# A change to a kernel

A Trainium2 kernel in Tile. Each change is traced through the code before it is run; then its result is given, and at the end why.

## The inputs

From the reference program:

~~~python
D_MODEL = 1024
BATCH = 1
SEQ = 256
DEPTH = 2
F32 = jnp.float32
GRID_W = 64
CTX_LEN = 256
N_BRANCH = 4
MIX_W = 512
HEAD_DIM = 64
RMS_EPS = 1e-6
HY_BANDS = 16
HY_EMB = 1 + 2 * HY_BANDS
HY_FFN = 64
HY_DECAY_TARGET = 1e-2
HY_SHORT_PCT = 0.3
HY_LONG_PCT = 1.5
RW_HEADS = MIX_W // HEAD_DIM
RW_DECAY_RANK = 64
RW_A_RANK = 64
RW_G_RANK = 128
RW_DECAY_SCALE = 0.606531
RW_GN_EPS = 64e-5
RW_SPLITS = (MIX_W, MIX_W, MIX_W, RW_DECAY_RANK, RW_DECAY_RANK, RW_A_RANK, RW_A_RANK, RW_G_RANK)
RW_IN = sum(RW_SPLITS)
S5_GROUP = 16
S5_GROUPS = MIX_W // S5_GROUP
S5_STATE = 64
S5_DT_MIN = 1e-3
S5_DT_MAX = 1e-1
GLA_HEADS = 4
GLA_DK = MIX_W // 2
GLA_DV = MIX_W
GLA_HK = GLA_DK // GLA_HEADS
GLA_HV = GLA_DV // GLA_HEADS
GLA_GATE_RANK = 16
GLA_GATE_NORM = 16.0
GLA_CHUNK = 64
GLA_SPLITS = (GLA_DK, GLA_DK, GLA_DV, GLA_DV, GLA_GATE_RANK, GLA_GATE_RANK)
GLA_IN = sum(GLA_SPLITS)
D_FF = 2816
N_EXPERTS = 8
TOP_K = 2
D_FF_EXPERT = 3584
MOE_BLOCK = 128
N_MOE = DEPTH // 2
~~~

The reference program's inputs, by name, type and shape:

~~~text
x: float32 [1, 256, 1024]
c: float32 [1, 1024]
ctx: float32 [1, 256, 1024]
c_ctx: float32 [1024]
ada_w: float32 [2, 1024, 6144]
ada_b: float32 [2, 6144]
norm_mix_g: float32 [2, 1024]
norm_ffn_g: float32 [2, 1024]
w_in: float32 [2, 1024, 9632]
hy_conv_w: float32 [2, 3, 1536]
hy_conv_b: float32 [2, 1536]
hy_f_w1: float32 [2, 33, 64]
hy_f_b1: float32 [2, 64]
hy_f_w2: float32 [2, 64, 64]
hy_f_b2: float32 [2, 64]
hy_f_w3: float32 [2, 64, 1024]
hy_f_b3: float32 [2, 1024]
hy_bias: float32 [2, 512]
rw_mu: float32 [2, 2, 1920]
rw_w0: float32 [2, 2, 512]
rw_w_up: float32 [2, 2, 64, 512]
rw_a0: float32 [2, 2, 512]
rw_a_up: float32 [2, 2, 64, 512]
rw_g_up: float32 [2, 128, 512]
rw_k_k: float32 [2, 512]
rw_k_a: float32 [2, 512]
rw_r_k: float32 [2, 8, 64]
rw_ln_g: float32 [2, 512]
rw_ln_b: float32 [2, 512]
s5_a_re: float32 [2, 2, 32, 64]
s5_a_im: float32 [2, 2, 32, 64]
s5_log_dt: float32 [2, 2, 32]
s5_b_re: float32 [2, 32, 64, 16]
s5_b_im: float32 [2, 32, 64, 16]
s5_c_re: float32 [2, 32, 16, 64]
s5_c_im: float32 [2, 32, 16, 64]
s5_d: float32 [2, 512]
s5_glu_w: float32 [2, 512, 512]
s5_glu_b: float32 [2, 512]
gla_gate_up: float32 [2, 2, 16, 256]
gla_gate_b: float32 [2, 2, 256]
gla_norm_g: float32 [2, 128]
w_branch: float32 [2, 4, 512, 1024]
w_out: float32 [2, 1024, 1024]
ffn_w1: float32 [1, 1024, 2816]
ffn_w3: float32 [1, 1024, 2816]
ffn_w2: float32 [1, 2816, 1024]
moe_router_w: float32 [1, 1024, 8]
moe_router_b: float32 [1, 8]
moe_w1: float32 [1, 8, 1024, 3584]
moe_w3: float32 [1, 8, 1024, 3584]
moe_w2: float32 [1, 8, 3584, 1024]
final_norm_g: float32 [1024]
~~~

## The kernel

This version passes the check below. Parts that the changes do not touch are left out, as marked.

~~~python
import math
from contextlib import ExitStack
import numpy as np
import concourse.bass as bass
import concourse.tile as tile
from concourse import mybir
F32 = mybir.dt.float32
FR = mybir.dt.float32r
I32 = mybir.dt.int32
U32 = mybir.dt.uint32
AF = mybir.ActivationFunctionType
OP = mybir.AluOpType
# ... lines 13 to 15 left out
NL = 2
T = 256
# ... lines 18 to 184 left out
def host_consts():
# ... lines 186 to 197 left out
    bd = np.zeros((128, 128), f)
    bd[:64, :64] = 1
    bd[64:, 64:] = 1
# ... lines 201 to 205 left out
    sl, tl = s2 % 64, t2 % 64
    crf = ((sl <= tl).astype(f) - (sl <= 31).astype(f)) * same / 16
    cuf = (sl <= tl) * same / 16
    crb = ((sl >= tl).astype(f) - (sl >= 32).astype(f)) * same / 16
    cub = (sl >= tl) * same / 16
    lcf = (sl > tl) * same / 16
    lcb = (sl < tl) * same / 16
    c["glac"] = np.concatenate([crf, cuf, crb, cub, lcf, lcb, (sl <= tl) * same, (sl >= tl) * same],
# ... lines 214 to 239 left out
    c["rwc"] = np.concatenate([mf, mb, bd, rst, np.concatenate([J, J], axis=0), lo16, 1 - lo16], axis=1)
    return c
RWC = {"mf": (0, 128), "mb": (128, 128), "bd": (256, 128), "rst": (384, TT), "J": (384 + TT, 64), "lo": (448 + TT, 1), "hi": (449 + TT, 1)}
# ... lines 243 to 247 left out
NB = (dict(ar=3, bkt=3, B_=2, fv=3, sr=3), dict(ar=3, bkt=3, B_=3, fv=3, sr=3))
SB = ({}, dict(ph=2, sc=2, BT=2))
class Trunk:
# ... lines 251 to 255 left out
        self.PS = ctx.enter_context(tc.tile_pool(name="psum", bufs=1, space=PSUM))
        self.banks(mm=(0, 1, 2), mx=(3, 4, 5, 6, 7))
# ... lines 258 to 285 left out
    def ps(self, name):
        r = self.rings[name]
        b = r[0][r[1] % len(r[0])]
        r[1] += 1
        return self.PS.tile([128, 512], F32, name=f"bank{b}", tag=f"bank{b}", bufs=1)
    def mm_ps(self):
        return self.ps("mm")
    def mx_ps(self):
        return self.ps("mx")
    def mm(self, out, lhsT, rhs, start=True, stop=True):
        return self.nc.tensor.matmul(out, lhsT, rhs, start=start, stop=stop, skip_group_check=True)
    def wsplit(self, src, cols=1024, pool=None, hi="a", lo="p", bufs=None):
        pool = pool or self.W
        out = []
        for o in range(0, cols, 512):
# ... lines 301 to 305 left out
            self.split(w[:, 0:n], wh[:, 0:n], wl[:, 0:n], hi, lo)
# ... lines 307 to 310 left out
    def split(self, x, xh, xl, hi="a", lo="p"):
        nc = self.nc
        if hi == "a":
            nc.scalar.activation(xh, x, AF.Copy)
# ... lines 315 to 319 left out
        self.mm(out, wh, xh, start=start, stop=False)
        self.mm(out, wh, xl, start=False, stop=False)
        self.mm(out, wl, xh, start=False, stop=stop)
# ... lines 323 to 327 left out
    def ada(self, l, r, pool, ring="mx", nb=5):
# ... lines 329 to 337 left out
        pp = self.ps(ring)
# ... lines 339 to 351 left out
        mps = self.ps(ring)
# ... lines 353 to 370 left out
    def norm(self, h, g, sc, sh, out, s0=0, lo=None, pool=None):
        nc = self.nc
        with ExitStack() as es:
            pl = es.enter_context(self.tc.tile_pool(name="normp", bufs=1))
            ts = slice(s0 * T, TT)
            ss = self.mx_ps()
# ... lines 377 to 383 left out
            bc = self.mx_ps()
            for t in range(2 * s0, 4):
                self.mm(bc[:, t * 128:t * 128 + 128], rs[:, t:t + 1].to_broadcast([128, 128]), self.ident)
# ... lines 387 to 394 left out
            nc.vector.scalar_tensor_tensor(am, sc, 1.0, g[:, :, None].to_broadcast([128, 8, 2]), op0=OP.add,
                                           op1=OP.mult)
            for k in range(8):
                for s in range(s0, 2):
                    sl = slice(s * T, s * T + T)
                    b = sh[:, k, s:s + 1]
                    if lo is None:
                        x = out[:, k]
                        nc.vector.scalar_tensor_tensor(x, h[s][:, k], am[:, k, s:s + 1], bc[:, sl], op0=OP.mult,
# ... lines 404 to 407 left out
                    nc.vector.scalar_tensor_tensor(x, h[s][:, k], am[:, k, s:s + 1], bc[:, sl], op0=OP.mult,
                                                   op1=OP.mult)
                    nc.scalar.activation(out[:, k, sl], x, AF.Identity, bias=b)
                    nc.vector.scalar_tensor_tensor(lo[:, k, sl], x, b, out[:, k, sl].bitcast(F32), op0=OP.add,
# ... lines 412 to 418 left out
    def shift(self, p, ts, ct, out):
        nc = self.nc
        s0 = ts.start // T
        pv = p.rearrange("p (s t) -> p s t", s=2)[:, s0:ts.stop // T, :]
        ov = out.rearrange("p (s t) -> p s t", t=T)
        mu0, mu1 = self.v("rw_mu", ct), self.v("rw_mu", 15 + ct)
        nc.scalar.activation(ov, pv, AF.Copy, scale=self.rwm[:, ct:ct + 1])
        nc.vector.scalar_tensor_tensor(ov[:, :, 1:T], pv[:, :, 0:T - 1], mu0, ov[:, :, 1:T], op0=OP.mult, op1=OP.add)
        nc.vector.scalar_tensor_tensor(ov[:, :, 0:T - 1], pv[:, :, 1:T], mu1, ov[:, :, 0:T - 1], op0=OP.mult,
                                       op1=OP.add)
    def rwkv(self, l, dst, yo):
        nc, A, tc = self.nc, self.A, self.tc
        last = l == NL - 1
        full = slice(0, TT)
        ots = slice(T, TT) if last else full
        c0 = 2 if last else 0
        cc = range(c0, 4)
        q0, nq = 2 * c0, 8 - 2 * c0
        no = TT - ots.start
        V_, G_ = nc.vector, nc.gpsimd
        self.banks(mm=(0, 1), mx=(2, 3), bx=(4, 5, 6), po=(7,))
        with ExitStack() as es:
# ... lines 441 to 463 left out
            Wt = R.tile([128, 16, 128], F32, name="Wz")
            G_.memset(Wt, 0.0)
            bd = self.rc("bd")
            def pre(i):
# ... lines 468 to 481 left out
                p = self.mx_ps()
                self.mm(p, bd, t_)
# ... lines 484 to 490 left out
            for i in range(4):
                up, kt, vt, rt, nkk = nxt
                ks = R.tile([128, no], F32, name="ksum")
                U = R.tile([128, 2, 8, 2, 64], F32, name="U")
                SG, AR, BKT, BB, FV, PT = [], [], [], [], [], []
                self.phase(f"rw{l}.{i}.up")
                dec = [self.mm_ps() for _ in range(2)]
                rat = [self.ps("bx") for _ in range(2)]
                for z, (pz, x) in enumerate(((dec, twd), (rat, sad))):
                    for d in range(2):
                        self.mm(pz[d], up[64 * d:64 * d + 64, z], x[64 * d:64 * d + 64, :])
                for d in range(2):
# ... lines 503 to 507 left out
                    way = slice(None, None, 1 - 2 * d)
# ... lines 509 to 511 left out
                    if d == 0:
                        G_.memset(PP[:, :, 0:1], 1.0)
                        Pc, Pv, Pt = PP[:, :, 1:65], PP[:, :, 0:64], cv[:, :, 63]
                    else:
                        G_.memset(PP[:, :, 64:65], 1.0)
# ... lines 517 to 527 left out
                    if d == 0:
                        G_.tensor_copy(ks, kd[:, ots])
                    else:
                        G_.tensor_add(ks, ks, kd[:, ots])
# ... lines 532 to 542 left out
                    if q0:
                        G_.tensor_mul(alr[:, 0:q0], ck[:, 0:q0], rv(Pv)[:, 0:q0])
                    al2 = alr[:, q0:].rearrange("p (c z b) t -> p c z b t", z=2, b=2)
                    ar = al2[:, :, 1]
                    two = (lambda x: x.rearrange("p (c b) t -> p c b t", b=2))
                    G_.tensor_mul(al2[:, :, 0], two(ck[:, q0:]), two(rv(Pv)[:, q0:]))
                    V_.tensor_mul(ar, two(rt.rearrange("p (c t) -> p c t", t=64)), two(Pc[:, q0:8]))
                    bkt = R.tile([128, 8, 128], F32, name="bkt", bufs=NB[l]["bkt"])
                    for q in range(2):
                        pt = self.mx_ps()
# ... lines 553 to 556 left out
                        nc.scalar.activation(bkt[:, 4 * q:4 * q + 4, :], pt, AF.Copy)
                    B_ = R.tile([128, 8, 128], F32, name="B_", bufs=NB[l]["B_"])
                    pt = self.mx_ps()
                    for c2 in range(4):
                        nc.tensor.transpose(pt[:, c2 * 128:c2 * 128 + 128], al2[:, c2 - c0, 0] if c2 >= c0 else alr[:, 2 * c2:2 * c2 + 2], self.ident)
                    nc.scalar.activation(B_[:, :, 0:64], pt.rearrange("p (s k) -> p s k", s=8), AF.Copy)
                    fv = R.tile([128, 8, 2, 64], F32, name="fv", bufs=NB[l]["fv"])
                    pt = self.mx_ps()
                    if d == 0:
                        for c2 in range(4):
                            nc.tensor.transpose(pt[:, c2 * 128:c2 * 128 + 128], vt[:, c2 * 128:c2 * 128 + 128],
                                                self.ident)
                        ev, od = 0, 64
                    else:
                        for o in range(2):
                            sl = slice(64 * o, 64 * o + 64)
                            self.mm(pt[sl], self.rc("J")[sl], FV[0][sl, 1 - o:8:2])
                        ev, od = 64, 0
                    ptv = pt.rearrange("p (c h v) -> p c h v", c=4, h=2)
                    nc.scalar.activation(fv[64:128, 0:8:2], ptv[ev:ev + 64], AF.Copy)
                    nc.scalar.activation(fv[0:64, 1:8:2], ptv[od:od + 64], AF.Copy)
                    sr = R.tile([128, nq, 2, 64], F32, name="sr", bufs=NB[l]["sr"])
                    o = 0 if d == 0 else 128
                    mka, mkr = self.rwc[:, o:o + 64], self.rwc[:, o + 64:o + 128]
                    for lo in (0, 2):
                        w = 2 if lo >= c0 else 1
                        pa = [self.mx_ps()[:, 0:256 * w].rearrange("p (c b z t) -> p c b z t", c=2, b=2, z=w)
                              for _ in range(2)]
                        for e in range(2):
                            c2 = lo + e
                            for par in range(2):
                                for h in range(2):
                                    hs = slice(64 * h, 64 * h + 64)
                                    self.mm(pa[h][:, e, par], BK[hs, c2, 2 * par:2 * par + 2, :],
                                            al2[hs, c2 - c0, :, par] if w == 2 else alr[hs, 2 * c2 + par, :])
                        for h in range(2):
                            sl = slice(2 * lo + h, 2 * lo + 4, 2)
                            V_.tensor_mul(U[:, d, sl], pa[h][:, :, :, 0],
                                          mka[:, None, None, :].to_broadcast([128, 2, 2, 64]))
                            if w == 2:
                                V_.tensor_mul(sr[:, 2 * lo + h - q0:2 * lo + 4 - q0:2], pa[h][:, :, :, 1],
                                              mkr[:, None, None, :].to_broadcast([128, 2, 2, 64]))
                    pt = self.mx_ps()
                    ptv = pt.rearrange("p (s v) -> p s v", s=8)
                    for c2 in range(4):
                        for h in range(2):
                            for par in range(2):
                                kr = 64 * (1 - par)
                                self.mm(ptv[64 * par:64 * par + 64, 2 * c2 + h, :],
                                        U[kr:kr + 64, d, 2 * c2 + h, par], fv[kr:kr + 64, 2 * c2 + par, h, :])
                    nc.scalar.activation(B_[:, :, 64:128], ptv, AF.Copy)
                    self.fill(3 if self.early else FQ[l][i][d])
                    SG.append(sr), AR.append(ar), BKT.append(bkt), BB.append(B_), FV.append(fv), PT.append(pt_)
                self.phase(f"rw{l}.{i}.inv")
                bv = R.tile([128, no], F32, name="bv")
                V_.scalar_tensor_tensor(ks, rt, self.v("rw_rk", i), ks, op0=OP.mult, op1=OP.mult)
                p = self.mx_ps()
                self.mm(p[:, ots], bd, ks)
                V_.tensor_mul(bv, p[:, ots], vt[:, ots])
                At = R.tile([128, 1024], F32, name="Ai")
                Xt = R.tile([128, 1024], F32, name="Xi")
                Pt_ = R.tile([128, 1024], F32, name="Pr")
                lo16, hi16 = self.rc("lo"), self.rc("hi")
                Ai = At[:, 0:512].rearrange("p (t s) -> p t s", t=16)
                A16 = At[:, 512:768].rearrange("p (t s) -> p t s", t=16)
                for q in range(4):
                    b = q % 2
                    src = U[32 * q:32 * q + 32, :, :, q // 2, 32 * b:32 * b + 32].rearrange(
# ... lines 625 to 633 stand in the diff
                G_.memset(Xt[:, 0:512], 0.0)
                G_.memset(Xt[:, 0:512:33], 1.0)
                for s in range(15):
                    n, m = 15 - s, s + 1
                    pv = At[:, 768:768 + n * m].rearrange("p (a b) -> p a b", a=n)
                    V_.tensor_mul(pv, A16[:, s + 1:16, s:s + 1].to_broadcast([128, n, m]),
                                  Xi[:, s:s + 1, 0:m].to_broadcast([128, n, m]))
                    V_.tensor_add(Xi[:, s + 1:16, 0:m], Xi[:, s + 1:16, 0:m], pv)
                nc.scalar.activation(X2n, Xi.rearrange("p t s -> p s t")[:, :, None, :].to_broadcast([128, 16, 2, 16]),
                                     AF.Copy)
                V_.tensor_copy(X2[:, :, 1, :], Xi)
                xt = Pt_[:, 0:512].rearrange("p (t e z) -> p t e z", t=16, e=2)
                xn = Pt_[:, 512:1024].rearrange("p (s e z) -> p s e z", s=16, e=2)
                V_.transpose(Pt_[:, 0:512], Xt[:, 0:512])
                V_.transpose(Pt_[:, 512:1024], Xt[:, 512:1024])
                p1, p2 = self.mx_ps(), self.mx_ps()
                V_.memset(p1[:, 0:256], 0.0)
                V_.memset(p2[:, 0:256], 0.0)
                p1v, p2v = [x[:, 0:256].rearrange("p (z t) -> p z t", z=16) for x in (p1, p2)]
                T1 = At[:, 0:256].rearrange("p (z t) -> p z t", z=16)
                for z in range(16):
                    for q in range(4):
                        r16 = slice(32 * q, 32 * q + 16)
                        o = 32 * (q % 2) + 16
                        self.mm(p1v[r16, z], U[r16, z // 8, z % 8, q // 2, o:o + 16], xn[r16, :, 0, z])
                nc.scalar.activation(T1, p1v, AF.Copy)
                for z in range(16):
                    for q in range(4):
                        r16 = slice(32 * q, 32 * q + 16)
                        self.mm(p2v[r16, z], T1[r16, z], xt[r16, :, 1, z])
                for q in range(4):
                    sl = slice(32 * q, 32 * q + 32)
                    wt = Wt[sl, :, sl].rearrange("p z (e t) -> p e t z", e=2)
# ... lines 667 to 672 stand in the diff
                    y = dst()
                self.fill(FQ[l][i][2])
                if i < 3:
                    nxt = pre(i + 1)
                self.phase(f"rw{l}.{i}.fil")
                self.fill(FQ[l][i][5])
                po = self.ps("po")
                EV, GG, ZZ = [], [], []
                self.phase(f"rw{l}.{i}.b0")
                for d in range(2):
                    Ev = R.tile([128, 4, 2, 64], F32, name="Ev", tag="O" if d else "Ev")
                    EV.append(Ev)
                    B_, fv = BB[d], FV[d]
                    for q in range(2):
# ... lines 687 to 709 stand in the diff
                        nc.scalar.activation(fv[0:64, 4 * q:4 * q + 4:2], fvv[0:64], AF.Copy)
                        V_.tensor_copy(fv[64:128, 4 * q + 1:4 * q + 4:2], fvv[64:128])
                for d in range(2):
                    GT = R.tile([128, 8, 128], F32, name="GT", tag=("S1" if d else "S0") if last else "Ai" if d else "Pr")
                    GG.append(GT)
                    Ev, bkt = EV[d], BKT[d]
                    pts = [self.ps("bx") for _ in range(2)]
                    for pt in pts:
# ... lines 718 to 745 stand in the diff
                    pts = [self.ps("bx") for _ in range(2)]
                    for c2 in cc:
                        for h in range(2):
                            for par in range(2):
                                o = 64 * par
                                self.mm(pts[par][64 * h:64 * h + 64, c2 * 64:c2 * 64 + 64],
                                        Ev[o:o + 64, c2, h], sr[o:o + 64, 2 * c2 + h - q0, par, :])
                    for par in range(2):
                        V_.tensor_add(re[:, par:nq:2],
                                      pts[par][:, c0 * 64:256].rearrange("p (c t) -> p c t", t=64),
                                      ar[:, :, par])
                    for c in range(q0, 8):
                        for h in range(2):
                            self.mm(po[64 * h:64 * h + 64, 64 * c:64 * c + 64], fv[:, c, h, :],
                                    sr[:, 2 * (c // 2) + h - q0, c % 2, :], start=(d == 0 and c == q0), stop=False)
# ... lines 761 to 767 stand in the diff
                O = R.tile([128, TT], F32, name="O")
                nc.scalar.activation(O[:, ots], po[:, ots], AF.Copy)
                pm = self.ps("bx")
                self.mm(pm[:, ots], bd, O[:, ots])
                V_.scalar_tensor_tensor(O[:, ots], pm[:, ots], -1.0 / 64, O[:, ots], op0=OP.mult, op1=OP.add)
                sq = R.tile([128, TT], F32, name="gsq", tag="Ev")
                nc.scalar.activation(sq[:, ots], O[:, ots], AF.Square)
                pm = self.ps("bx")
                self.mm(pm[:, ots], bd, sq[:, ots])
                nc.scalar.activation(sq[:, ots], pm[:, ots], AF.Sqrt, bias=self.eps[:, 1:2], scale=1.0 / 64)
                V_.reciprocal(sq[:, ots], sq[:, ots])
                V_.scalar_tensor_tensor(O[:, ots], O[:, ots], self.v("rw_lng", i), sq[:, ots], op0=OP.mult,
                                        op1=OP.mult)
                V_.scalar_tensor_tensor(O[:, ots], O[:, ots], self.v("rw_lnb", i), bv, op0=OP.add, op1=OP.add)
                pg = self.ps("bx")
                self.mm(pg[:, ots], up[:, 2], sgd)
                V_.tensor_mul(y[:, i, ots.start - yo:TT - yo], O[:, ots], pg[:, ots])
        self.banks(mm=(0, 1, 2), mx=(3, 4, 5, 6, 7))
        return y
    def gla(self, l, dst, yo):
        nc, A, tc = self.nc, self.A, self.tc
        last = l == NL - 1
        full, lat = slice(0, TT), slice(T, TT)
        ots = lat if last else full
        t0 = 2 if last else 0
        tts = range(t0, 4)
        nt = 4 - t0
        y = dst()
        with ExitStack() as es:
            R = es.enter_context(tc.tile_pool(name="gl1", bufs=1))
            R2 = es.enter_context(tc.tile_pool(name="gl2", bufs=2))
            cst = R.tile([128, 1024], F32, name="glac")
            nc.scalar.dma_start(cst, A["glac"])
            gup = R.tile([33, 512], F32, name="glaup")
            nc.scalar.dma_start(gup, A["gla_up"][l])
            ngh = R.tile([128, 1], F32, name="glangh")
            nc.vector.tensor_scalar(ngh, self.v("gla_ng"), 0.5, None, op0=OP.mult)
            def perm(x):
                return x[:, lat].rearrange("p (r c) -> p c r", r=4)
            def evac(o, p, scale=1.0, s0=0):
                if s0 == 0:
                    nc.scalar.activation(o[:, 0:T], p[:, 0:T], AF.Copy, scale=scale)
                nc.scalar.activation(o[:, lat].rearrange("p (c r) -> p c r", r=4), perm(p), AF.Copy, scale=scale)
            gdT = R.tile([33, TT], F32, name="gdT")
            p = self.proj(l, "glagd", full, lo="v")
            evac(gdT[0:32], p[0:32])
            nc.gpsimd.memset(gdT[32:33, :], 1.0)
            lg = R.tile([128, 4, 512], F32, name="lg")
            ex = R.tile([128, 4, 512], F32, name="lge")
            for t in range(4):
                p = self.mx_ps()
                self.mm(p, gdT[:, t * 128:t * 128 + 128], gup)
# ... lines 820 to 829 left out
            for i in range(2):
                p = self.proj(l, f"glaq{i}", ots, lo="v")
                evac(qt[:, i], p, 0.125, 1 if last else 0)
            vt = R.tile([128, 4, 512], F32, name="gv")
            for i in range(4):
# ... lines 835 to 837 left out
                p = self.mx_ps()
                for t in range(4):
                    nc.tensor.transpose(p[:, t * 128:t * 128 + 128], vf[:, t * 128:t * 128 + 128], self.ident)
                nc.scalar.activation(vt[:, :, i * 128:i * 128 + 128], p.rearrange("p (t f) -> p t f", t=4), AF.Copy)
            kT = R.tile([128, 4, 2, 128], F32, name="gkT")
            for i in range(2):
                p = self.mx_ps()
                for t in range(4):
                    nc.tensor.transpose(p[:, t * 128:t * 128 + 128], kt[:, i, t * 128:t * 128 + 128], self.ident)
                nc.scalar.activation(kT[:, :, i, :], p.rearrange("p (t d) -> p t d", t=4), AF.Copy)
            kL = R.tile([128, 4, 2, 256], F32, name="gkL")
            for t in range(4):
                p = self.mx_ps()
# ... lines 851 to 854 left out
                nc.vector.tensor_mul(kL[:, t], kL[:, t],
                                     kT[:, t].rearrange("p i f -> p (i f)")[:, None, :].to_broadcast([128, 2, 256]))
# ... lines 857 to 862 left out
            for i in range(2):
                EE, QQ, SS, KK = [], [], [], []
                for d in range(2):
                    E = R2.tile([128, 4, 2, 128], F32, name="gE", bufs=2)
                    En = R2.tile([128, 4, 128], F32, name="gEn", bufs=1)
                    for q in range(2):
                        p = self.mx_ps()
# ... lines 870 to 872 left out
                        pv = p.rearrange("p (t b f) -> p t b f", t=2, b=2)
                        nc.scalar.activation(E[:, 2 * q:2 * q + 2], pv, AF.Exp)
                        nc.scalar.activation(En[:, 2 * q:2 * q + 2], pv[:, :, 0, :], AF.Exp, scale=-1.0)
                    qq = R2.tile([128, 4, 2, 128], F32, name="gqq", bufs=2)
                    kk = R2.tile([128, 4, 128], F32, name="gkk", bufs=2)
                    nc.vector.tensor_mul(qq[:, t0:4], E[:, t0:4],
                                         qt[:, i].rearrange("p (t f) -> p t f", t=4)[:, t0:4, None, :].to_broadcast(
# ... lines 880 to 884 left out
                    for par in range(2):
                        p = self.mx_ps()
                        o = 64 * par
# ... lines 888 to 894 left out
                    for n in range(7):
                        c, cn = order[n], order[n + 1]
                        u = pu[c % 2][:, (c // 2) * 128:(c // 2) * 128 + 128]
                        if n == 0:
                            nc.vector.tensor_copy(S[:, cn], u)
                        else:
                            lastcol = 64 * (c % 2) + (63 if d == 0 else 0)
                            nc.vector.scalar_tensor_tensor(S[:, cn], S[:, c], E[:, c // 2, 1, lastcol:lastcol + 1], u,
                                                           op0=OP.mult, op1=OP.add)
                    QQ.append(qq), SS.append(S), KK.append(kk)
                for h in range(2):
                    o = 64 * h
                    for d in range(2):
                        p = self.mx_ps()
# ... lines 909 to 911 left out
                        nc.vector.copy_predicated(scz[h, d][:, t0:4],
                                                  msk[:, None, :].to_broadcast([128, nt, 128]),
# ... lines 914 to 916 left out
                    po = self.mx_ps()
                    for t in tts:
                        tgt = po[:, t * 128:t * 128 + 128]
                        self.mm(tgt, sc[:, t, :], vt[:, t, (2 * i + h) * 128:(2 * i + h) * 128 + 128], start=True,
                                stop=False)
                        for par in range(2):
                            c = 2 * t + par
                            for d in range(2):
                                if c == (0 if d == 0 else 3):
                                    continue
                                self.mm(tgt[64 * par:64 * par + 64], QQ[d][o:o + 64, t, 1, 64 * par:64 * par + 64],
                                        SS[d][o:o + 64, c, :], start=False, stop=(d == 1))
                    nc.scalar.activation(Ot[:, t0:4, 2 * i + h, :], po.rearrange("p (t f) -> p t f", t=4)[:, t0:4],
                                         AF.Copy)
# ... lines 931 to 943 left out
            nc.vector.tensor_mul(Ot[:, t0:4].rearrange("p t h f -> p (t h) f"),
                                 Ot[:, t0:4].rearrange("p t h f -> p (t h) f"),
                                 st[:, 0:n16][:, :, None].to_broadcast([128, n16, 128]))
            for h in range(4):
                p = self.mx_ps()
                for t in tts:
                    nc.tensor.transpose(p[:, t * 128:t * 128 + 128], Ot[:, t, h, :], self.ident)
                if not last:
# ... lines 952 to 979 left out
    def s5(self, l, y, yo):
        nc, A, tc = self.nc, self.A, self.tc
        last = l == NL - 1
        cw = 32 if last else 64
        cl = 64 - cw
        ots = slice(T, TT) if last else slice(0, TT)
        V_, G_ = nc.vector, nc.gpsimd
        with ExitStack() as es:
# ... lines 988 to 991 left out
            par = R.tile([128, 3, 32], F32, name="s5par")
            nc.scalar.dma_start(par, A["s5p"][l])
# ... lines 994 to 999 left out
            are, aim, ldt = par[:, 0], par[:, 1], par[:, 2]
# ... lines 1001 to 1004 left out
            with tc.tile_pool(name="s50", bufs=1) as Q:
                Vt = Q.tile([128, 32, 4, 16], F32, name="s5V")
                pv = [self.ps(q) for q in ("pd", "pd", "mx", "ot")]
                for j in range(4):
                    for k2, (wh, wl) in enumerate(self.wsplit(A["win"][l, WIN[f"s5{j}"]])):
                        k = 2 * j + k2
                        for tl in range(4):
                            xh, xl = self.hh[:, k, tl:TT:4], self.hl[:, k, tl:TT:4]
                            self.mm(pv[tl], xh, wh, start=(k == 0), stop=False)
                            self.mm(pv[tl], xh, wl, start=False, stop=False)
                            self.mm(pv[tl], xl, wh, start=False, stop=(k == 7))
# ... lines 1016 to 1022 left out
                jx = cst[:, 0:16][:, None, :].to_broadcast([128, 32, 16])
                G_.tensor_mul(pm, zr[:, :, None].to_broadcast([128, 32, 16]), jx)
# ... lines 1025 to 1029 left out
                G_.tensor_mul(pt, red[:, :, None].to_broadcast([128, 32, 16]), jx)
# ... lines 1031 to 1033 left out
                G_.tensor_mul(pw[:, 0], pw[:, 0], pm)
                G_.tensor_mul(pw[:, 1], pw[:, 1], pm)
# ... lines 1036 to 1052 left out
                G_.memset(FB[:, :, 32, :], 0.0)
                fr_b, fi_b = [f[:, :, None].to_broadcast([128, 32, 16]) for f in (fre, fim)]
                V_.tensor_mul(FB[:, 0, 0:32], fr_b, bcB[:, 0])
                G_.tensor_mul(pt, fi_b, bcB[:, 1])
                V_.tensor_sub(FB[:, 0, 0:32], FB[:, 0, 0:32], pt)
                V_.tensor_mul(FB[:, 1, 0:32], fr_b, bcB[:, 1])
                G_.tensor_mul(pk, fi_b, bcB[:, 0])
                V_.tensor_add(FB[:, 1, 0:32], FB[:, 1, 0:32], pk)
                for tl in range(4):
                    nc.scalar.activation(Vt[:, :, tl, :], pv[tl].rearrange("p (g q) -> p g q", g=32), AF.Copy)
                for g4 in range(8):
                    p = self.mx_ps()
                    for g in range(4):
                        self.nc.tensor.transpose(p[0:64, g * 128:g * 128 + 128], Vt[:, 4 * g4 + g], self.ident)
                    pv = p.rearrange("p (g c h) -> p g c h", g=4, h=2)
                    nc.scalar.activation(uC[0:64, 4 * g4:4 * g4 + 4], pv[0:64, :, :, 0], AF.Copy)
                    V_.tensor_copy(uC[64:128, 4 * g4:4 * g4 + 4], pv[0:64, :, :, 1])
                    self.fill(1)
            Q = es.enter_context(tc.tile_pool(name="s52", bufs=1))
            NB = self.s5bufs
# ... lines 1073 to 1075 left out
            kk = slice(cl, 64)
            for b in range(4):
# ... lines 1078 to 1080 left out
                pd = [self.ps("pd") for _ in range(2)]
                for hb in range(2):
                    gs = slice(8 * b + 4 * hb, 8 * b + 4 * hb + 4)
                    def outer(o, c, kind, eng, src):
                        eng.tensor_mul(o, pw[:, c, gs, kind:kind + 8][:, :, :, None].to_broadcast(sh),
                                       src[:, :, None, :].to_broadcast(sh))
# ... lines 1087 to 1093 left out
                    outer(f4(tmp), 1, 0, G_, bcC[:, 1, gs])
# ... lines 1095 to 1097 left out
                    outer(f4(tmp), 1, 0, G_, bcC[:, 0, gs])
# ... lines 1099 to 1109 left out
                    outer(f4(tmp), 1, 8, G_, FB[:, 1, gs])
# ... lines 1111 to 1113 left out
                    outer(f4(tmp), 1, 8, G_, FB[:, 0, gs])
# ... lines 1115 to 1117 left out
                    for c in range(2):
                        p = self.mx_ps()
                        for g in range(4):
                            nc.tensor.transpose(p[:, g * 128:g * 128 + 128], WB[:, c, g], self.ident)
                        nc.scalar.activation(BT[:, c].rearrange("p g f -> p (g f)"), p, AF.Copy)
                    self.phase(f"s5{l}.{b}.{hb}.X")
                    X = Q.tile([128, 2, 4, 64], F32, name="s5X", bufs=SB[l].get("X", 1))
                    p = self.mx_ps()
# ... lines 1126 to 1128 left out
                    nc.scalar.activation(X[0:64].rearrange("p c g k -> p (c g k)"), p[0:64], AF.Copy)
                    nc.scalar.activation(X[64:128].rearrange("p c g (s k) -> p (c g s) k", s=2)[:, :, ::-1],
                                         p[64:128].rearrange("p (g k) -> p g k", k=32), AF.Copy)
# ... lines 1132 to 1135 left out
                    G_.tensor_mul(ph, rd8[:, gs][:, :, None].to_broadcast([128, 4, 64]),
                                  cst[:, 16:80][:, None, :].to_broadcast([128, 4, 64]))
# ... lines 1138 to 1140 left out
                    nc.scalar.activation(D0, r8[:, gs][:, :, None].to_broadcast([128, 4, 64]), AF.Copy)
                    G_.memset(D0[:, :, 0:1], 0.0)
                    Z = Q.tile([128, 2, 4, 64], F32, name="s5Z", bufs=SB[l].get("Z", 1))
                    ta = Q.tile([128, 2, 4, 64], F32, name="s5a", bufs=SB[l].get("a", 1))
                    G_.memset(Z[:, :, :, 0:1], 0.0)
                    a_, z_ = slice(0, 63), slice(1, 64)
                    for c in range(2):
                        V_.tensor_mul(Z[:, c, :, z_], X[:, c, :, a_], cs_t[:, :, z_])
                        G_.tensor_mul(ta[:, c, :, z_], X[:, 1 - c, :, a_], sn_t[:, :, z_])
                    V_.tensor_add(Z[:, 0, :, z_], Z[:, 0, :, z_], ta[:, 0, :, z_])
                    V_.tensor_sub(Z[:, 1, :, z_], Z[:, 1, :, z_], ta[:, 1, :, z_])
                    S = Q.tile([128, 2, 4, 64], F32, name="s5S", bufs=SB[l].get("S", 1))
                    for c in range(2):
                        V_.tensor_tensor_scan(fl(S[:, c]), fl(D0), fl(Z[:, c]), 0.0, OP.mult, OP.add)
# ... lines 1155 to 1159 left out
                    for c in range(2):
                        V_.tensor_mul(u1[:, c, :, kk], S[:, c, :, kk], cs_t[:, :, kk])
                        G_.tensor_mul(u2[:, c, :, kk], S[:, 1 - c, :, kk], sn_t[:, :, kk])
# ... lines 1163 to 1169 left out
                nc.scalar.activation(mc[:, :, 112:240], pf, AF.Copy)
                nc.scalar.activation(mc[:, :, 0:112], pb[:, :, 0:112], AF.Copy)
# ... lines 1172 to 1175 left out
                gb = slice(8 * b, 8 * b + 8)
# ... lines 1177 to 1184 left out
                py = self.ps("ot")
# ... lines 1186 to 1203 left out
                for th in range(2):
                    p = self.ps("ot")
# ... lines 1206 to 1209 left out
                    pv = p[:, 0:4 * rr_].rearrange("p (t h c) -> p t h c", t=4, h=2)
                    for h in range(2):
                        nc.scalar.activation(
                            y[64 * h:64 * h + 64, b, :].rearrange("p (c t) -> p t c", t=8)[:, 4 * th:4 * th + 4],
                            pv[0:64, :, h], AF.Copy)
# ... lines 1215 to 1217 left out
            pg = [self.ps(q)[:, 0:n] for q in ("pd", "pd", "mx", "mx")]
# ... lines 1219 to 1228 left out
    def hyena(self, l, y, yo):
        nc, A, tc = self.nc, self.A, self.tc
        last = l == NL - 1
# ... lines 1232 to 1234 left out
        with ExitStack() as es:
# ... lines 1236 to 1239 left out
            with tc.tile_pool(name="hy0", bufs=1, side="right") as Q:
# ... lines 1241 to 1261 left out
                hs = Q.tile([128, 2, 2, 512], F32, name="hys")
# ... lines 1263 to 1284 left out
            R2 = es.enter_context(tc.tile_pool(name="hy2", bufs=self.hybufs, side="right"))
            def conv(name, i, ct, out):
                p = self.proj(l, f"hy{name}{i}", ots, lo="v")
                pv = p.rearrange("p (s t) -> p s t", s=2)[:, s0:2, :]
# ... lines 1289 to 1294 left out
            for i in range(4):
# ... lines 1296 to 1309 left out
                for kt in range(2):
                    p = self.ps("hx")
                    U = p.rearrange("p (b s c) -> p b s c", b=2, s=2)[:, :, s0:2]
# ... lines 1313 to 1343 left out
    def fillers(self, l, gd, gs):
        nc = self.nc
        if l == 0:
            with self.tc.tile_pool(name="adap", bufs=1, side="right") as pool:
# ... lines 1348 to 1381 left out
    def merge(self, l, acc, gt1, h, pool):
# ... lines 1383 to 1391 left out
        for d in range(8):
# ... lines 1393 to 1396 left out
            for s in range(s0, 2):
                sl = slice((s - s0) * T, (s - s0) * T + T)
# ... lines 1399 to 1401 left out
    def ffn(self, h, hh, hl, gt2):
        nc, A, tc = self.nc, self.A, self.tc
        NF = DFF // 128
        with ExitStack() as es:
# ... lines 1406 to 1420 left out
            for d in range(8):
# ... lines 1422 to 1428 left out
                for s in range(2):
                    sl = slice(s * T, s * T + T)
# ... lines 1431 to 1490 left out
    def moe_pass(self, h, gt2, base, hf, q, G, slots, hfs=None):
        nc, A, tc = self.nc, self.A, self.tc
        with ExitStack() as es:
# ... lines 1494 to 1536 left out
            R2 = es.enter_context(tc.tile_pool(name=f"mq{base}", bufs=1, side="right"))
            X = [R2.tile([128, 8, 4, CAP], FR, name=f"mX{z}") for z in range(2)]
            PT = R2.tile([128, 8, T], F32, name="mPT")
# ... lines 1540 to 1622 left out
                            old, py = pp, [self.ps("py"), self.ps("py")]
# ... lines 1624 to 1647 left out
    def run(self):
# ... lines 1649 to 1658 left out
        hs = ExitStack()
# ... lines 1660 to 1668 left out
        with tc.tile_pool(name="ada0", bufs=1) as pl:
# ... lines 1670 to 1672 left out
        for l in range(NL):
            last = l == NL - 1
# ... lines 1675 to 1681 left out
            with ExitStack() as es:
# ... lines 1683 to 1691 left out
                if self.dumps and f"hn{l}" in self.dumps:
                    t = self.nc.dram_tensor(f"dbg_hn{l}", [128, 8, TT], F32, kind="ExternalOutput").ap()
                    with tc.tile_pool(name="dbg", bufs=1) as db:
# ... lines 1695 to 1705 left out
                def br(nm, m, y, where):
# ... lines 1707 to 1712 left out
                    with tc.tile_pool(name="brp", **where) as B_:
# ... lines 1714 to 1737 left out
                with tc.tile_pool(name="ys5", bufs=1) as YS:
# ... lines 1739 to 1768 left out
                with tc.tile_pool(name="mg", bufs=1) as mg:
# ... lines 1770 to 1834 left out
~~~

## The check

Each version is built for the chip and then run in the instruction-level simulator with its race detector on. The run must end, and the outputs must be finite and agree with the reference within bounds. A version can fail by a data race, a semaphore race, a deadlock, NaN or inf, wrong values, a read of memory that it has not written, or a refusal by the build. The simulator fills memory that was never written with NaN and refuses most reads of bytes that still belong to an earlier tile. Tile gives a tile its slot at its first write; tiles of one tag take their slots in the order in which the code first writes them, while other ready work may be reordered; a deadlock over slots is found when the kernel is built. The race detector takes semaphore waits and drains, with what follows from them, as order. Queue order serves between TensorE's matmuls and transposes, except in the row-tile case below; on another engine it does not order a compute instruction's write after an earlier compute instruction's read, whatever the distance. It also counts as data races, when nothing orders them, two engines on one PSUM bank and 32-partition quadrant, reads included; two matmuls from different row tiles of one tiling mode into one bank and quadrant; and two Pool instructions in which different Q7 cores both read or both write the same 16 partitions, the cores being counted from each operand's start partition. A wait on an engine's compute instruction covers its earlier compute instructions. Most reads of SBUF or PSUM bytes last written under another tensor's name are refused, padding included.

## Change 1, to the kernel above

~~~diff
--- before.py
+++ after.py
@@ -625,9 +625,6 @@
                         "p d s (e t) -> p t e (d s)", e=2)
                     V_.transpose(Ai[32 * q:32 * q + 32], src)
                 V_.scalar_tensor_tensor(A16, Ai[:, :, 0:16], lo16, Ai[:, :, 16:32], op0=OP.mult, op1=OP.add)
-                U2 = R.tile([128, 2, 8, 32], F32, name="U2")
-                for o in (0, 64):
-                    G_.tensor_copy(U2[o:o + 32], U[o:o + 32, :, :, o // 64, 32:64])
                 X2 = Xt[:, 0:512].rearrange("p (t e s) -> p t e s", t=16, e=2)
                 X2n = Xt[:, 512:1024].rearrange("p (s e t) -> p s e t", s=16, e=2)
                 Xi = X2[:, :, 0, :]
@@ -667,6 +664,24 @@
                     nc.scalar.activation(wt[:, 0], xt[sl, :, 0, :], AF.Copy, scale=lo16[sl])
                     V_.scalar_tensor_tensor(wt[:, 1], xt[sl, :, 1, :], hi16[sl], p2v[sl].rearrange("p z t -> p t z"),
                                             op0=OP.mult, op1=OP.add)
+                p1, p2 = self.mx_ps(), self.mx_ps()
+                p1v, p2v = [x.rearrange("p (z t) -> p z t", z=16) for x in (p1, p2)]
+                Wn = Pt_[:, 0:512].rearrange("p (z t) -> p z t", z=16)
+                T2 = At[:, 512:1024].rearrange("p (z t) -> p z t", z=16)
+                for o in (0, 64):
+                    sl = slice(o, o + 32)
+                    V_.transpose(Wn[sl], Wt[sl, :, sl])
+                for z in range(16):
+                    for o in (0, 64):
+                        self.mm(p1v[o + 32:o + 64, z], U[o:o + 32, z // 8, z % 8, o // 64, 32:64], Wn[o:o + 32, z])
+                nc.scalar.activation(T2[32:64], p1v[32:64], AF.Copy)
+                V_.tensor_copy(T2[96:128], p1v[96:128])
+                for z in range(16):
+                    for o in (0, 64):
+                        hi = slice(o + 32, o + 64)
+                        self.mm(p2v[o:o + 32, z], T2[hi, z], Wt[hi, z, hi])
+                nc.scalar.activation(Wt[0:32, :, 32:64], p2v[0:32], AF.Copy)
+                V_.tensor_copy(Wt[64:96, :, 96:128], p2v[64:96])
                 while self.early:
                     self.fill(1)
                 if i == 0:
@@ -687,23 +702,7 @@
                         py = self.ps("bx")
                         pv = py.rearrange("p (s c) -> p s c", s=4)
                         for s in range(4):
-                            self.mm(pv[:, s, :], Wt[:, 8 * d + 4 * q + s, :], B_[:, 4 * q + s, :], start=(s == 0),
-                                    stop=False)
-                        y12 = R.tile([128, 2, 4, 128], F32, name="y12", tag=("S0" if q == 0 else "S1") if last else "Ai" if q == 0 else "Xi")
-                        y1, y2 = y12[:, 0], y12[:, 1]
-                        nc.scalar.activation(y1, pv, AF.Copy)
-                        p2 = self.ps("bx")
-                        p2v = p2.rearrange("p (s c) -> p s c", s=4)
-                        for s in range(4):
-                            for o in (0, 64):
-                                self.mm(p2v[o + 32:o + 64, s, :], U2[o:o + 32, d, 4 * q + s, :], y1[o:o + 32, s, :])
-                        V_.tensor_copy(y2[32:64], p2v[32:64])
-                        nc.scalar.activation(y2[96:128], p2v[96:128], AF.Copy)
-                        for s in range(4):
-                            for o in (32, 96):
-                                sl = slice(o, o + 32)
-                                self.mm(pv[sl, s, :], Wt[sl, 8 * d + 4 * q + s, sl], y2[sl, s, :], start=False,
-                                        stop=(s == 3))
+                            self.mm(pv[:, s, :], Wt[:, 8 * d + 4 * q + s, :], B_[:, 4 * q + s, :])
                         nc.scalar.activation(Ev[:, 2 * q:2 * q + 2].rearrange("p c h k -> p (c h) k"),
                                              pv[:, :, 0:64], AF.Copy)
                         fvv = pv.rearrange("p (c h) f -> p c h f", h=2)[:, :, :, 64:128]
@@ -718,28 +717,33 @@
                         self.mm(pt.rearrange("p (c k) -> p c k", c=4), self.identr,
                                 self.identr[:, None, :].to_broadcast([128, 4, 128]), start=True, stop=False)
                     for c2 in range(4):
-                        for par in range(2):
-                            o = 64 * par
-                            self.mm(pts[par][:, c2 * 128:c2 * 128 + 128], Ev[o:o + 64, c2],
-                                    bkt[o:o + 64, 2 * c2 + par, :], start=False)
-                    for par in range(2):
-                        V_.tensor_mul(GT[:, par:8:2, :], pts[par].rearrange("p (c k) -> p c k", c=4),
-                                      bd[:, None, :].to_broadcast([128, 4, 128]))
+                        for h in range(2):
+                            hs = slice(64 * h, 64 * h + 64)
+                            for par in range(2):
+                                o = 64 * par
+                                self.mm(pts[par][hs, c2 * 128 + 64 * h:c2 * 128 + 64 * h + 64], Ev[o:o + 64, c2, h],
+                                        bkt[o:o + 64, 2 * c2 + par, hs], start=False)
+                    V_.tensor_copy(GT[:, 0:8:2, :], pts[0].rearrange("p (c k) -> p c k", c=4))
+                    nc.scalar.activation(GT[:, 1:8:2, :], pts[1].rearrange("p (c k) -> p c k", c=4), AF.Copy)
                 self.fill(FQ[l][i][3])
                 self.phase(f"rw{l}.{i}.b1")
                 orders = ((0, 1, 2, 3, 4, 5, 6, 7), (3, 2, 1, 0, 7, 6, 5, 4))
                 for d in range(2):
-                    Z = R.tile([128, 8, 128], F32, name="Z", tag="Z" if d else "Z0" if last else "Xi")
+                    Z = R.tile([128, 8, 64], F32, name="Z", tag="Z" if d else "Z0")
                     G_.memset(Z[:, orders[d][0], :], 0.0)
                     ZZ.append(Z)
                 for n in range(7):
                     for d in range(2):
                         Z, c, cn = ZZ[d], orders[d][n], orders[d][n + 1]
                         pz = self.ps("bx")
-                        self.mm(pz[:, 0:128], BKT[d][:, c, :], FV[d][:, c], start=True, stop=(n == 0))
+                        for h in range(2):
+                            hs = slice(64 * h, 64 * h + 64)
+                            self.mm(pz[hs, 0:64], BKT[d][:, c, hs], FV[d][:, c, h], start=True, stop=(n == 0))
                         if n:
-                            self.mm(pz[:, 0:128], GG[d][:, c, :], Z[:, c, :], start=False)
-                        V_.tensor_scalar(Z[:, cn, :], pz[:, 0:128], PT[d][:, c:c + 1], None, op0=OP.mult)
+                            for h in range(2):
+                                hs = slice(64 * h, 64 * h + 64)
+                                self.mm(pz[hs, 0:64], GG[d][hs, c, hs], Z[hs, c, :], start=False)
+                        V_.tensor_scalar(Z[:, cn, :], pz[:, 0:64], PT[d][:, c:c + 1], None, op0=OP.mult)
                 for d in range(2):
                     Ev, Z, fv, sr, ar = EV[d], ZZ[d], FV[d], SG[d], AR[d]
                     re = R.tile([128, nq, 64], F32, name="re", bufs=2)
@@ -761,7 +765,7 @@
                     for c in range(q0, 8):
                         for h in range(2):
                             hs = slice(64 * h, 64 * h + 64)
-                            self.mm(po[hs, 64 * c:64 * c + 64], Z[hs, c, hs], re[hs, c - q0, :], start=False,
+                            self.mm(po[hs, 64 * c:64 * c + 64], Z[hs, c, :], re[hs, c - q0, :], start=False,
                                     stop=(d == 1 and c == 7))
                 self.fill(FQ[l][i][4])
                 self.phase(f"rw{l}.{i}.fin")
~~~

### Trace

1. The hunks in order.
 - Hunk 1 removes `U2` (SBUF, 2 KiB per partition) and its two Pool copies.
 - Hunk 2 adds two `mx` banks `p1`, `p2`, the view `Wn` of `Pt_[:, 0:512]`, the view `T2` of `At[:, 512:1024]`, two DVE transposes, 64 matmuls, and writes to `Wt[0:32, :, 32:64]` and `Wt[64:96, :, 96:128]`.
 - Hunk 3 leaves one matmul per `s` into `pv` and drops `y12`, one `bx` bank and the correction.
 - Hunk 4 computes only the two diagonal 64x64 blocks of `GT` and evacuates them by DVE and ACT without the mask. `Z` becomes `[128, 8, 64]` with tags `Z`/`Z0`, and `pz` becomes two 64-partition halves.
 - Hunk 5 reads `Z[hs, c, :]`.

2. Algebra of hunks 1 to 3. Write L and H for the diagonal 32-blocks of `Wt` at `lo` and `hi`, and V for `U[o:o+32, .., o//64, 32:64]`. The old code forms `pv[lo] = L^T B_lo` and `pv[hi] = H^T B_hi + H^T (V^T L^T B_lo)`. As lhsT, the single block `Wt[lo, hi]` must therefore be L V H. New: `Wn` = L^T, `p1v[hi] = V^T Wn = V^T L^T`, `T2` holds that, and `p2v[lo] = T2^T H = L V H`. It is stored at `Wt[0:32, :, 32:64]` for o=0 and `Wt[64:96, :, 96:128]` for o=64. The result agrees, with the transposes in the right places.

3. Index check. `z` runs over 0..15 as d*8+s: z=0 takes `U[.., 0, 0, ..]`, z=9 takes `U[.., 1, 1, ..]`, z=15 takes `U[.., 1, 7, ..]`. The reader uses `Wt[:, 8*d + 4*q + s, :]` with `B_[:, 4*q + s]`, the same numbering. Old `U2[.., d, 4*q+s, :]` matches too.

4. Does `V_.transpose(Wn[sl], Wt[sl, :, sl])` work per z? Input and output are `[32, 16, 32]`, so each run of 32 elements over 32 partitions is one 32x32 block, which is the block size the Trainium skill gives for the DVE transpose (its Vector engine page). The output is contiguous in groups of 32. The earlier call into `Ai[32 * q:32 * q + 32]` has the same block form with a strided source. Each new call uses one partition start, 0 or 64. Legal.

5. Are the read bytes written? `Wt[sl, :, sl]` is filled by `wt[:, 0]` (ACT) and `wt[:, 1]` (DVE) for all four q, covering e=0 and e=1, 16 columns each. `Wn` is written on partitions 0:32 and 64:96, and read only there. `p1v` gets 16*32 = 512 columns on 32:64 and 96:128; exactly those partitions are evacuated. `T2` is read on 32:64 and 96:128 only. `p2v` likewise on 0:32 and 64:96. Nothing unwritten is read.

6. Overlap with live data. `Wn` covers `xt`, whose last readers are the p2 matmuls and the `wt` writers. These are accesses of the same tile `Pt_`, so the tracked WAR edges order them. `T2` covers `A16` and the `pv` scratch at 768 onwards, both finished with; `T1` sits at 0:256 and does not overlap. Could a stale off-diagonal of `Wt` leak into iteration i=1? The next solve writes only diagonal blocks, reads only diagonal blocks, and then overwrites both off-diagonal blocks before `Wt[:, ...]` is read whole. The lower and cross-64 blocks keep the one memset of zero.

7. Bank ordering. `mx=(2,3)`: the old p1, p2 take one of each, and the new pair takes the same banks again. New p1 needs the `T1` evacuation done, and new p2 the four `wt` writes done; neither waits on the new pair, and no other `mx` user stands in between. Row tiles: p1 quadrant 1 receives only row tile 0, quadrant 3 only row tile 64; p2 quadrant 0 only row tile 32, quadrant 2 only 96. Within the new pair, different row tiles thus never meet in one bank and quadrant. ACT and DVE evacuate different quadrants. Closed both as collision and as cycle.

8. `start=True` on all z: the PSUM page of the Trainium skill states that it clears bits over bank x quadrants and leaves data. Every output here is complete in one matmul, so earlier columns stand. The same holds for the four `pv` matmuls of hunk 3 now that nothing accumulates afterwards.

9. `GT`. The identity matmul with `start=True` covers 128 partitions and 4*128 = 512 columns, so every byte and bit is set. For c2=3, h=1, par=1 the update is `pts[1][64:128, 448:512]` with lhsT `Ev[64:128, 3, 1]` (64x64) and rhs `bkt[64:128, 7, 64:128]`. Off-diagonal blocks keep the identity's zeros, which is what the `bd` mask gave. `pts[0]` gets row tile 0 only and `pts[1]` row tile 64 only. The DVE and ACT evacuations read different banks and write even and odd slots, 8 together.

10. Scan. First trip d=0, n=0: c=0, cn=1, `pz[0:64] = BKT[:, 0, 0:64]^T FV[:, 0, 0]`, then the h=1 half. The second half's `start=True` covers quadrants 2 and 3 only, so it does not disturb the first. Middle trip n=3: both starts come first, then `GG[hs, c, hs]` with `Z[hs, c, :]` adds into the same half. Last trip n=6, d=1: c=5, cn=4. The old 128-wide product had a block-diagonal `GG`, so its diagonal blocks were exactly these, and the final reader took only `Z[hs, c, hs]`. Is K=128 followed by K=64 in one quadrant a row-tile clash? They are not two row tiles of one tiling mode. `po` already mixes K=128 `fv[:, c, h, :]` with K=64 `Z[hs, ...]`, and the pair here has that same shape. Each quadrant sees only one 64-row tile, h's own.

11. `Z` bytes: the memset writes slot `orders[d][0]` in full and seven trips write the other seven, 64 columns each. All eight are defined for `Z[hs, c, :]`.

12. Tags and space. For l=0, `U2` gives back 2 KiB, `Z` shrinks by 2 KiB, and `Z0` adds 2 KiB. For l=1 all three shrink. `Ai`, `Xi`, `S0` and `S1` each lose an intermediate user. `GT` d=1 takes `Ai` after `T2`'s last read, and `GT` d=0 takes `Pr` after `Wn`'s; both reads come earlier in code, so no slot cycle forms. `bx` has three banks and at most two are held by a pair. The omitted allocations cannot be totalled, but the printed change is not growth.

13. Weighing. The riskiest new access is the read-back of `Wt` and `Pt_` views during the composed inverse. It closes on same-tile tracking and on the complete coverage counted in step 5. The PSUM row-tile question closes on step 7. Precision changes only by reassociating fp32 products. The forecast is that the version passes, with residual risk in omitted lines and the simulator's view of mixed tile sizes.

Verdict before the run: it passes the check (chance of passing: 88 in 100).

### Result

The version passed the check. It also gave the right result on a Trainium2 chip.

## Why change 1 passed

A near version read memory that it had not written, or went out of bounds:

~~~text
RuntimeError: Attempt to read data for psum tensor bank5_1710 (id: 60) accessed memory that's potentially conflicting with
  - bank5_1622 (line 290, 
~~~

From that version to this one:

~~~diff
--- before.py
+++ after.py
@@ -739,5 +739,5 @@
                         for h in range(2):
                             hs = slice(64 * h, 64 * h + 64)
-                            self.mm(pz[hs, 0:64], BKT[d][:, c, hs], FV[d][:, c, h], start=(h == 0), stop=(n == 0))
+                            self.mm(pz[hs, 0:64], BKT[d][:, c, hs], FV[d][:, c, h], start=True, stop=(n == 0))
                         if n:
                             for h in range(2):
~~~

The place that could break most easily is the split of `pz` into two 64-partition halves. On its first trip each half holds what an earlier `bx` user of that bank left there.

The PSUM page of the Trainium skill gives the deciding rule. A matmul with `first_mm` clears the bits of its bank only in the 32-partition quadrants it writes. A matmul without it adds wherever the bit is still set. The h=0 matmul writes `pz[0:64, 0:64]`, so it clears quadrants 0 and 1 and never touches 2 and 3. The printed `start=True` for both h lets the h=1 matmul clear its own quadrants. Its wide clear does not reach the first half, so the later `GG[d][hs, c, hs]` matmuls with `start=False` add to fresh sums.

The near version differs only in `start=(h == 0)`. Its h=1 matmul then accumulates in quadrants 2 and 3 over an older tile's bytes. The message refuses a read of `bank5_1710` that conflicts with `bank5_1622`. Bank 5 belongs to `bx=(4, 5, 6)`, the ring that `pz` uses. The message does not name the instruction, but the h=1 matmul is the likely reader, as the changed line is the sole difference. By the skill page the chip would add stale sums there without an error; that was not run.

The trace in hindsight. The forecast was right. Step 10 decided it: "The second half's `start=True` covers quadrants 2 and 3 only". It used this to show that the first half is safe, and did not say that the second half needs its own clear.

Step 9 is false in "`pts[1]` row tile 64 only": that bank first takes the K=128 `identr` matmul, whose row tile is 0. Step 12 is false for l=1 in "`GT` d=1 takes `Ai`" and in d=0 taking `Pr`: there the tags are `S1` and `S0`.

Step 12 left the space total to omitted allocations. The pass settles space, slots and the `Wt`, `Pt_` and `At` reuse for the build and simulator, and the chip run returned the right result.

To carry over. When a change splits one full-height PSUM matmul into partition halves, check that the first matmul in each set of 32-partition quadrants has its own `start=True`, because a start in one half clears nothing in the other.
